# A change to a kernel

A Trainium2 kernel in raw Bass. Each change is traced through the code before it is run; then its result is given, and at the end why.

## The inputs

From the reference program:

~~~python
D_MODEL = 1024
BATCH = 1
SEQ = 1024
DEPTH = 2
CHUNK = 64
SSD_HEADS = 16
SSD_HEAD_DIM = 64
SSD_INNER = SSD_HEADS * SSD_HEAD_DIM
SSD_GROUPS = 2
SSD_STATE = 128
SSD_CONV = 4
SSD_CHUNK = CHUNK
SSD_CONV_DIM = SSD_INNER + 2 * SSD_GROUPS * SSD_STATE
SGU_BLOCK = 128
SGU_GROUPS = 8
SGU_WIDTH = 1024
SGU_GROUP_DIM = SGU_WIDTH // SGU_GROUPS
EVEN_IN = SSD_INNER + SSD_CONV_DIM + SSD_HEADS + 2 * SGU_WIDTH
EVEN_MIX = SSD_INNER + SGU_WIDTH
DIFF_HEADS = 8
DIFF_HEAD_DIM = 64
DIFF_V_DIM = 2 * DIFF_HEAD_DIM
DIFF_QK = DIFF_HEADS * 2 * DIFF_HEAD_DIM
Q_BLOCK = 128
D_FF = 4 * D_MODEL
DEEPNORM_ALPHA = (2 * DEPTH) ** 0.25
DEEPNORM_BETA = (8 * DEPTH) ** -0.25
N_EVEN = (DEPTH + 1) // 2
N_ODD = DEPTH // 2
LN_EPS = 1e-5
kernel_name = 'hybrid_ssd_sgu_diffattn_deepnorm'
~~~

## The kernel

This version passes the check below. Parts that the changes do not touch are left out, as marked.

~~~python
import math
from contextlib import ExitStack, contextmanager
import concourse.bass as bass
from concourse import mybir
F32 = mybir.dt.float32
F32R = mybir.dt.float32r
ALU = mybir.AluOpType
ACT = mybir.ActivationFunctionType
P = 128
D = 1024
SEQ = 1024
KT = D // P
TT = SEQ // P
HALF = 512
F_FF = 4 * D
HEADS = 16
HPT = 2
GROUPS = 2
TPG = KT // GROUPS
CONV = 4
CHUNK = 64
QK = D
SGU_G = 8
DIFF_H = 8
ALPHA = 4.0 ** 0.25
EPS = 1e-5
LAMBDA_INIT = 0.8 - 0.6 * math.exp(-0.3)
SCALE = 64 ** -0.5
NEG = -1e30
SHARED = 46400 // 4 + TT * D
COL_Z, COL_X = 0, D
COL_B = 2 * D
COL_C = COL_B + GROUPS * P
COL_DT = COL_C + GROUPS * P
COL_U = COL_DT + HEADS
COL_V = COL_U + D
N_DT, N_SSD = 0, 1
SSD_TILES = 2 + 2 * TPG
N_SGU = N_SSD + GROUPS * SSD_TILES
N_MLP0 = N_SGU + SGU_G
N_ATT = N_MLP0 + F_FF // P
N_MLP1 = N_ATT + 3 * DIFF_H
N_END = N_MLP1 + F_FF // P
Q_SSD = 0
Q_V = Q_SSD + KT
Q_SGU = Q_V + KT
Q_MLP0 = Q_SGU + SGU_G
Q_ATT = Q_MLP0 + F_FF // P
Q_MLP1 = Q_ATT + DIFF_H
Q_END = Q_MLP1 + F_FF // P
D_SSD = 0
D_SGU = D_SSD + KT // 2
D_MLP0 = D_SGU + SGU_G // 2
D_MLP1 = D_MLP0 + F_FF // P // 2
D_END = D_MLP1 + F_FF // P // 2
H_SGU = KT
H_MLP0 = H_SGU + SGU_G
H_MLP1 = H_MLP0 + F_FF // P
ROW_CW, ROW_CB, ROW_NW, ROW_SUB = 0, CONV * 12, CONV * 12 + 12, CONV * 12 + 20
ROWS = ROW_SUB + 1
SMALL = 11
DA, ACS, DT, DECAY, CHUNKDECAY = range(5)
ORDER = [7, 0, 6, 1, 5, 2, 4, 3]
BLOCKS = TT + 1
GROUP = ((0, 1, 6, 7), (2, 3, 4, 5))
UP_AT = {0: (0, 0), 1: (0, 1), 2: (1, 0), 3: (1, 1), 5: (2, 0), 7: (2, 1)}
UNITS = [(s, b) for gr in GROUP for s in gr for b in range(2)]
UNITS_AT = {0: (0, 0), 1: (0, 3), 2: (3, 6), 3: (6, 8), 4: (8, 10), 5: (10, 12), 6: (12, 14), 7: (14, 16)}
class Chain:
    def __init__(self, eng, sem):
        self.eng, self.sem, self.k, self.off = eng, sem, 0, 0
    def __call__(self, ins):
        ins.then_inc(self.sem, 1)
        self.k += 1
        self.eng.wait_ge(self.sem, self.off + self.k)
    @contextmanager
    def loop(self, times, steps):
        with self.eng.Fori(0, times) as i:
            off, k = self.off, self.k
            if steps:
                self.off = self.off + i * steps
            yield i
            assert self.k - k == steps, (self.k - k, steps)
            self.off, self.k = off, k + steps * times
class Index:
    def __init__(self, at, off=0, half=0):
        self.at, self.off, self.half = at, off, half
    def __add__(self, k):
        return Index(self.at + k, self.off, self.half)
    def count(self, k, per=1):
        return self.off * per + (self.at * per + k)
    @property
    def slot(self):
        return self.at % 2
    def filled(self):
        return self.half * 16 + 16 * (self.at // 2 + 1)
def build(nc, t, out):
    with ExitStack() as ctx:
        program(nc, ctx, t, out)
def program(nc, ctx, t, out):
    def sb(name, shape, dt=F32, at=None):
        return (at or ctx).enter_context(nc.sbuf_tensor(name, shape, dt))
    def sem(name):
        return ctx.enter_context(nc.semaphore(name))
    act_hi = sb("act_hi", [P, KT, SEQ], F32R)
    act_lo = sb("act_lo", [P, KT, SEQ], F32R)
# ... lines 107 to 112 left out
    wd_hi = sb("wd_hi", [P, 2, D], F32R)
    wd_lo = sb("wd_lo", [P, 2, D], F32R)
    ident = sb("ident", [P, P])
    ones = sb("ones", [P, P])
    feat = sb("feat", [P, ROWS])
    skip = sb("skip", [P, KT])
    stats = sb("stats", [P, 2, 2, 6])
    moments = sb("moments", [P, 2, 4])
    rms = sb("rms", [P, GROUPS, TT])
    lam = sb("lam", [P, 8])
    cols = sb("cols", [P, 8])
    spare = sb("spare", [P, 1])
    inv0 = sb("inv0", [P, 2, TT])
    ostat = sb("ostat", [P, 3, TT])
    def share(*tensors, at=None):
        at = at or ctx
        return [sb(name, shape, dt, at) for name, shape, dt in tensors]
    at = ExitStack()
    big, = share(("big", [P, TT, D], F32), at=at)
# ... lines 132 to 163 left out
    acc = sb("acc", [P, TT, D])
# ... lines 165 to 168 left out
    up_ps = [ctx.enter_context(nc.psum_tensor(f"up_ps{i}", [P, SEQ], F32)) for i in range(2)]
    dn_ps = [ctx.enter_context(nc.psum_tensor(f"dn_ps{i}", [P, SEQ], F32)) for i in range(2)]
# ... lines 171 to 173 left out
    acc_in = sem("acc_in")
# ... lines 175 to 183 left out
    dn_free = sem("dn_free")
    hid_rounded = sem("hid_rounded")
    hid_ready = sem("hid_ready")
    tr_done = sem("tr_done")
    tr_rounded = sem("tr_rounded")
    tr_split = sem("tr_split")
    acc_ready = sem("acc_ready")
    ln_in = sem("ln_in")
    ln_var = sem("ln_var")
    ln_std = sem("ln_std")
    ln_done = sem("ln_done")
    dve_step = sem("dve_step")
    act_step = sem("act_step")
    par_t = sem("par_t")
    feat_ready = sem("feat_ready")
# ... lines 199 to 233 left out
    v_evac = sem("v_evac")
# ... lines 235 to 253 left out
    du_free = sem("du_free")
# ... lines 255 to 272 left out
    def halves(x):
        return x.rearrange("p (b n) -> p b n", b=2)
    def eight(ps):
        return ps[:, :].rearrange("p (k n) -> p k n", k=KT)
    def mlp_load(eng, load, l, n0):
        with eng.Fori(0, F_FF // P // 2) as i:
            for u in range(2):
                load(Index(n0 + u, i * 2, i), t["mlp_w_up"][l], (i * 2 + u) * P)
    def mlp_strips(eng, strip, l, q0):
        with eng.Fori(0, F_FF // P // 2) as i:
            for u in range(2):
                strip(Index(q0 + u, i * 2, i), t["mlp_w_down"][l], i * 2 * P + u * P)
    def ln_load(eng, number, gname, bname, l):
        eng.wait_ge(ln_done, TT * number)
        eng.dma_start(gam[:, :], t[gname][l].partition_broadcast(P)).then_inc(ln_in, 16)
        eng.dma_start(bet[:, :], t[bname][l].partition_broadcast(P)).then_inc(ln_in, 16)
    def wait_piece(eng, p):
        if p % 4 == 3:
            eng.wait_ge(v_done, TT * (p // 4 + 1))
        else:
            eng.wait_ge(v_piece, p // 4 * 3 + p % 4 + 1)
    def ebuf(s):
        w = (s + 1) * P
        return slice(0, w) if s >= 4 else slice(BLOCKS * P - w, BLOCKS * P)
    def four(ps):
        return ps.rearrange("p (k n) -> p k n", k=4)
    def hid_group(hid, gr):
        pairs = hid[:, 0, :].rearrange("p (a n) -> p a n", n=2 * P)
        return pairs[:, 0:4:3, :] if gr == 0 else pairs[:, 1:3, :]
    def group_ps(ps, gr):
        return ps.rearrange("p (a n) -> p a n", n=2 * P)
    block = ctx.enter_context(nc.Block())
    @block.sync
    def _(sp_):
        def load(n, w, col):
            if n.at >= 2:
                sp_.wait_ge(wu_split, n.count(-1))
            sp_.dma_start(wu_raw[:, n.slot], w.rearrange("(k p) n -> p k n", p=P)[:, :, bass.ds(col, P)]
                          ).then_inc(wu_in[n.slot], 16)
        for i in range(4):
            sp_.dma_start(big[:, 2 * i:2 * i + 2, :], x_tok[:, 2 * i:2 * i + 2, :]).then_inc(x_in[i], 16)
        load(Index(N_DT), w_in, COL_DT)
        for g in range(GROUPS):
# ... lines 316 to 336 left out
        def strip(q, w, row):
            if q.at >= 2:
                pool.wait_ge(wd_split, q.count(-1))
            pool.dma_start(wd_raw[:, q.slot], w[bass.ds(row, P), :]).then_inc(wd_in[q.slot], 16)
# ... lines 341 to 351 left out
        for dst, src in small:
# ... lines 353 to 393 left out
        def att_strip(q, row):
            pool.wait_ge(wd_split, q.count(0))
            pool.dma_start(wd_raw[:, 0], w_out1[bass.ds(row, P), :]).then_inc(wd_in[q.slot], 16)
# ... lines 397 to 405 left out
    def _(pe):
        mm = nc.tensor.matmul
        def three(ps, hi, lo, mhi, mlo, start, stop):
            mm(ps, hi, mhi, start=start, stop=False)
            mm(ps, hi, mlo, start=False, stop=False)
            return mm(ps, lo, mhi, start=False, stop=stop)
        def up(n):
            pe.wait_ge(wu_split, n.count(1))
            for b in range(2):
                if n.at >= 2:
                    pe.wait_ge(up_free, n.count(b - 3, 2))
                for k in range(KT):
                    cut = slice(b * HALF, (b + 1) * HALF)
                    last = three(up_ps[n.slot][:, cut], wu_hi[:, n.slot, k, :], wu_lo[:, n.slot, k, :],
                                 act_hi[:, k, cut], act_lo[:, k, cut], k == 0, k == KT - 1)
                last.then_inc(up_done, 1)
        def down(d, width, q, h):
            pe.wait_ge(wd_split, q.count(width))
            for s in range(TT):
                if 8 * d.at + s >= 2:
                    pe.wait_ge(dn_free, d.count(s - 1, TT))
                for c in range(width):
                    if s == 0:
# ... lines 429 to 432 left out
                            cut = slice(b * HALF, (b + 1) * HALF)
                            last = mm(dn_ps[s % 2][:, cut], st[:, row, tok], mv[:, w, cut],
                                      start=(c == 0 and (st, mv) == (hid_hi, wd_hi)),
                                      stop=(c == width - 1 and st is hid_lo))
                last.then_inc(dn_done, 1)
        def transposes(src, number):
            for s in range(TT):
                if s >= 2:
                    pe.wait_ge(tr_split, TT * number + s - 1)
                if number == 0:
                    pe.wait_ge(x_in[s // 2], 16)
                else:
                    pe.wait_ge(ln_done, TT * number + s + 1)
                for k in range(KT):
                    last = nc.tensor.transpose(up_ps[s % 2][:, k * P:(k + 1) * P], src[:, s, k * P:(k + 1) * P],
                                               ident[:, :])
                last.then_inc(tr_done, 1)
            pe.wait_ge(tr_split, TT * (number + 1))
        pe.wait_ge(consts, 7)
        transposes(big, 0)
        pe.wait_ge(small_in, 16 * SMALL)
        nc.tensor.transpose(dn_ps[0][:, 0:ROWS], rows[:, :], ident[0:ROWS, 0:ROWS])
        pe.wait_ge(feat_ready, 1)
        nc.tensor.transpose(dn_ps[0][:, HALF:HALF + KT], d_rep[:, :], ident[0:KT, 0:KT]).then_inc(par_t, 1)
        up(Index(N_DT))
        pe.wait_ge(up_free, 2)
# ... lines 459 to 468 left out
        for g in range(GROUPS):
# ... lines 470 to 484 left out
            with pe.Fori(0, TPG) as j:
                J = Index(g * TPG, j)
                xn = Index(n + 2, j * 2, j)
                def running_sums(head, ps):
                    for c in range(TT):
                        last = mm(ps[:, c * P:(c + 1) * P], parj[:, c, DA, head:head + 1].broadcast_to([P, P]),
                                  upper[:, :], start=True, stop=True, skip_group_check=True)
                    last.then_inc(cum_done, 1)
# ... lines 493 to 573 left out
        def mlp(n0, q0, d0, h0):
            with pe.Fori(0, F_FF // P // 2) as i:
                for u in range(2):
                    up(Index(n0 + u, i * 2, i))
                down(Index(d0, i), 2, Index(q0, i * 2, i), Index(h0, i * 2))
# ... lines 579 to 583 left out
        def up_half(n, b):
            if b == 0:
                pe.wait_ge(wu_split, n.count(1))
            pe.wait_ge(up_free, n.count(b, 2))
            for k in range(KT):
                last = three(fill_ps, wu_hi[:, n.slot, k, :], wu_lo[:, n.slot, k, :],
                             act_hi[:, k, b * HALF:(b + 1) * HALF], act_lo[:, k, b * HALF:(b + 1) * HALF],
                             k == 0, k == KT - 1)
            last.then_inc(up_done, 1)
        def scores(parity, k):
            s = ORDER[k]
            width = (s + 1) * P
            (qh, ql), (kh, kl) = qs[parity], ks[parity]
            for m in range(2):
                d = slice(m * 64, (m + 1) * 64)
                for at in range(0, width, HALF):
                    cut = slice(at, min(at + HALF, width))
                    last = three(dn_ps[m][:, cut], qh[d, s * P:(s + 1) * P], ql[d, s * P:(s + 1) * P],
                                 kh[d, cut], kl[d, cut], True, True)
            last.then_inc(s_done, 1)
        def units(H, at, to):
            for x in range(at, to):
                s, b = UNITS[x]
                pe.wait_ge(du_free, H.count(x, 2 * TT)) if H.at or x else None
                for st, mv in ((hid_hi, wd_hi), (hid_hi, wd_lo), (hid_lo, wd_hi)):
                    last = mm(unit_ps, st[:, 0, s * P:(s + 1) * P], mv[:, 0, b * HALF:(b + 1) * HALF],
                              start=(mv is wd_hi and st is hid_hi), stop=(st is hid_lo))
                last.then_inc(du_done, 1)
        def sums_of_squares(H, gr):
            pe.wait_ge(osq_done, H.count(gr + 1, 2))
            for c in range(4):
                last = mm(unit_ps[:, c:c + 1], osq[:, c * P:(c + 1) * P], ones[:, 0:1], start=True, stop=True,
                          skip_group_check=True)
            last.then_inc(osum_done, 1)
        def head(H, parity, n, down, more):
            prev = H + -1
            for k in range(TT):
                s = ORDER[k]
                K = k
# ... lines 623 to 693 left out
        last_head = Index(DIFF_H - 1)
        pe.wait_ge(du_free, last_head.count(0, 2 * TT))
        sums_of_squares(last_head, 1)
        pe.wait_ge(os_dve, last_head.count(2, 2))
        pe.wait_ge(wd_split, Q_MLP1)
        units(last_head, 0, 2 * TT)
# ... lines 700 to 702 left out
    def _(act):
        fn = nc.scalar.activation
        def round_up_weights(n):
            act.wait_ge(wu_in[n.slot], n.filled())
            if n.at >= 2:
                act.wait_ge(up_done, n.count(-2, 2))
            fn(wu_hi[:, n.slot], wu_raw[:, n.slot], ACT.Copy).then_inc(wu_rounded, 1)
        def round_strip(q):
            act.wait_ge(wd_in[q.slot], q.filled())
            fn(wd_hi[:, q.slot], wd_raw[:, q.slot], ACT.Copy).then_inc(wd_rounded, 1)
        def round_act(number, s):
            act.wait_ge(tr_done, TT * number + s + 1)
            fn(act_hi[:, :, s * P:(s + 1) * P], eight(up_ps[s % 2]), ACT.Copy).then_inc(tr_rounded, 1)
        def deviation(number, s):
            act.wait_ge(ln_var, TT * number + s + 1)
            m = moments[:, s % 2, 2:3]
            fn(m, m, ACT.Sqrt).then_inc(ln_std, 1)
        round_up_weights(Index(N_DT))
        for s in range(TT):
            round_act(0, s)
        act.wait_ge(par_t, 1)
        act.wait_ge(lam_dve, 1)
        fn(lam[:, 0:2], lam[:, 0:2], ACT.Exp).then_inc(lam_act, 1)
        fn(feat[:, :], dn_ps[0][:, 0:ROWS], ACT.Copy)
        fn(skip[:, :], dn_ps[0][:, HALF:HALF + KT], ACT.Copy).then_inc(feat_done, 1)
        round_up_weights(Index(N_DT + 1))
        for b in range(2):
            act.wait_ge(up_done, b + 1)
            fn(dtT[:, b * HALF:(b + 1) * HALF], up_ps[0][0:HEADS, b * HALF:(b + 1) * HALF], ACT.Identity,
               bias=dtb[:, 0:1]).then_inc(up_free, 1)
        act.wait_ge(dt_tok, 1)
        fn(sp[:, 0, :], dn_ps[1][:, 0:P], ACT.Abs).then_inc(act_step, 1)
        act.wait_ge(act_step, 1)
        fn(sp[:, 1, :], sp[:, 0, :], ACT.Exp, scale=-1.0).then_inc(sp_act, 1)
        fn(a_row[:, :], a_row[:, :], ACT.Exp).then_inc(sp_act, 1)
        act.wait_ge(sp_dve, 1)
# ... lines 739 to 742 left out
        def conv_in(n, conv):
            for b in range(2):
                act.wait_ge(up_done, n.count(b + 1, 2))
                if b == 0 and conv.at >= 1:
                    act.wait_ge(conv_done, conv.count(0))
                fn(cin[:, CONV - 1 + b * HALF:CONV - 1 + (b + 1) * HALF], up_ps[n.slot][:, b * HALF:(b + 1) * HALF],
                   ACT.Copy).then_inc(up_free, 1)
        def silu_conv(conv, x):
            act.wait_ge(conv_done, conv.count(1))
            fn(x, x, ACT.Silu).then_inc(silu_done, 1)
        act.wait_ge(par_ready, 2)
        for g in range(GROUPS):
# ... lines 755 to 763 left out
            with act.Fori(0, TPG) as j:
                J = Index(g * TPG, j)
# ... lines 766 to 771 left out
                for head in range(HPT):
                    if head == 1:
                        for b in range(2):
                            act.wait_ge(up_done, (xn + 1).count(b + 1, 2))
                            fn(big[:, bass.ds(j + g * TPG, 1), b * HALF:(b + 1) * HALF],
                               up_ps[0][:, b * HALF:(b + 1) * HALF].unsqueeze(1), ACT.Silu).then_inc(up_free, 1)
                    act.wait_ge(cum_done, J.count(head + 1, HPT))
                    if head:
# ... lines 780 to 786 left out
        for j in range(KT):
            if j >= 2:
                act.wait_ge(ysq_used, j - 1)
            fn((mt, c_dec)[j % 2][:, :], big[:, j, :], ACT.Square).then_inc(ysq, 1)
        act.wait_ge(rms_var, 1)
        fn(rms[:, :, :], rms[:, :, :], ACT.Sqrt).then_inc(rms_std, 1)
        for c in range(2):
            round_strip(Index(Q_SSD + c))
        act.wait_ge(acc_in, 16)
        for s in range(TT):
            fn(acc[:, s, :], acc[:, s, :], ACT.Copy, scale=ALPHA).then_inc(acc_ready, 1)
        for m in range(KT // 2):
            if m:
                act.wait_ge(dn_done, TT * (D_SSD + m))
            for c in range(2):
                j = 2 * m + c
                if m:
                    round_strip(Index(Q_SSD + j))
                fn(hid_hi[:, c, :], big[:, j, :], ACT.Copy, scale=feat[:, ROW_NW + j:ROW_NW + j + 1]
                   ).then_inc(hid_rounded, 1)
        def v_out(b):
            for s in range(TT):
                act.wait_ge(v_done, b * TT + s + 1)
                ps = (up_ps, dn_ps)[s // 4][s % 4 // 2][:, (s % 2) * HALF:(s % 2 + 1) * HALF]
                fn(big[:, s, b * HALF:(b + 1) * HALF], ps, ACT.Gelu).then_inc(v_evac, 1)
        for p in range(KT):
            if p < 2:
                act.wait_ge(dn_done, TT * D_SGU)
            else:
                wait_piece(act, p - 2)
# ... lines 817 to 822 left out
        with act.Fori(0, SGU_G // 2) as i:
            for u in range(2):
                n = Index(N_SGU + u, i * 2, i)
                h = Index(KT + u, i * 2)
                round_up_weights(n + 1)
                act.wait_ge(dn_done, Index(D_SGU, i).count(0, TT))
                round_strip(Index(Q_SGU + u, i * 2, i))
                act.wait_ge(hid_ready, h.count(0))
# ... lines 831 to 834 left out
                act.wait_ge(uy_ready, Index(u, i * 2).count(1))
                fn(hid_hi[:, u, :], u_t[:, :], ACT.Copy).then_inc(hid_rounded, 1)
        def mlp(n0, q0, d0, h0, l):
            def turn(i, last):
                for u in range(2):
                    n = Index(n0 + u, i * 2, i)
                    h = Index(h0 + u, i * 2)
                    tile = Index(l * (F_FF // P) + u, i * 2)
                    if not (last and u):
                        round_up_weights(n + 1)
                    act.wait_ge(dn_done, Index(d0, i).count(0, TT))
                    round_strip(Index(q0 + u, i * 2, i))
                    act.wait_ge(hid_ready, h.count(0))
                    for b in range(2):
                        cut = slice(b * HALF, (b + 1) * HALF)
                        act.wait_ge(up_done, n.count(b + 1, 2))
                        fn(relu_h[:, b, :], up_ps[n.slot][:, cut], ACT.Relu).then_inc(up_free, 1)
                        act.wait_ge(up_free, n.count(b + 1, 2))
                        fn(hid_hi[:, u, cut], relu_h[:, b, :], ACT.Square).then_inc(sq_rounded, 1)
            turns = F_FF // P // 2
            with act.Fori(0, turns - l) as i:
                turn(i, False)
            if l:
                turn(turns - 1, True)
        def norm(number):
            deviation(number, 0)
            for s in range(TT):
                if s + 1 < TT:
                    deviation(number, s + 1)
                if number < 4:
                    round_act(number, s)
                    fn(acc[:, s, :], acc[:, s, :], ACT.Copy, scale=ALPHA).then_inc(acc_ready, 1)
        norm(1)
        mlp(N_MLP0, Q_MLP0, D_MLP0, H_MLP0, 0)
        norm(2)
        pt_ps, o_ps = up_ps[0][:, 0:HALF], up_ps[0][:, HALF:SEQ]
        fill_ps = up_ps[1][:, 0:HALF]
        def half_out(n, c, b, parity):
            if c < 2:
                act.wait_ge(up_done, (n + c).count(b + 1, 2))
                fn((qs, ks)[c][parity][0][:, b * HALF:(b + 1) * HALF], fill_ps, ACT.Copy).then_inc(qkv_rounded, 1)
        def weights(H, k, parity):
            act.wait_ge(negmax, H.count(k + 1, TT))
            for m in range(2):
                e = e01[:, m, ebuf(ORDER[k])]
                last = fn(e, e, ACT.Exp, bias=cols[:, 2 + m:3 + m], scale=SCALE, accum_out=cols[:, 4 + m:5 + m])
            last.then_inc(e_done, 1)
        def group_out(H, gr):
            act.wait_ge(o_done, H.count(gr + 1, 2))
            fn(osq, o_ps, ACT.Square).then_inc(osq_done, 1)
            fn(hid_group(hid_hi, gr), group_ps(o_ps, gr), ACT.Copy, scale=feat[:, ROW_SUB:ROW_SUB + 1]
               ).then_inc(hid_rounded_att, 1)
        def deviations(H):
            act.wait_ge(os_ready, H.count(1))
            fn(ostat[:, 1, :], ostat[:, 1, :], ACT.Sqrt).then_inc(os_std, 1)
# ... lines 890 to 919 left out
        def round_att_strip(H):
            q = Index(Q_ATT + H.at, H.off, H.half)
            act.wait_ge(wd_in[q.slot], q.filled())
            fn(wd_hi[:, 0], wd_raw[:, 0], ACT.Copy).then_inc(wd_rounded, 1)
# ... lines 924 to 933 left out
        last_head = Index(DIFF_H - 1)
        head(last_head, 1, Index(N_MLP1), True, False, True)
        group_out(last_head, 1)
        deviations(last_head)
        act.wait_ge(du_done, last_head.count(0, 2 * TT))
        round_att_strip(last_head)
        norm(3)
# ... lines 941 to 943 left out
    def _(dve):
        ts, tt, stt = nc.vector.tensor_scalar, nc.vector.tensor_tensor, nc.vector.scalar_tensor_tensor
        step = Chain(dve, dve_step)
        def split_up_weights(n):
            dve.wait_ge(wu_rounded, n.count(1))
            tt(wu_lo[:, n.slot], wu_raw[:, n.slot], wu_hi[:, n.slot], ALU.subtract).then_inc(wu_split, 1)
        def split_strip(q):
            dve.wait_ge(wd_rounded, q.count(1))
            tt(wd_lo[:, q.slot], wd_raw[:, q.slot], wd_hi[:, q.slot], ALU.subtract).then_inc(wd_split, 1)
        def split_act(number, s):
            dve.wait_ge(tr_rounded, TT * number + s + 1)
            cut = slice(s * P, (s + 1) * P)
            tt(act_lo[:, :, cut], eight(up_ps[s % 2]), act_hi[:, :, cut], ALU.subtract).then_inc(tr_split, 1)
        def add_down(d, scale=None):
            for s in range(TT):
                dve.wait_ge(dn_done, d.count(s + 1, TT))
                if d.at:
                    dve.wait_ge(dn_free, d.count(s - TT + 1, TT))
                if scale is None:
                    ins = tt(acc[:, s, :], dn_ps[s % 2][:, :], acc[:, s, :], ALU.add)
                else:
                    ins = stt(acc[:, s, :], dn_ps[s % 2][:, :], scale(s), acc[:, s, :], ALU.mult, ALU.add)
                ins.then_inc(dn_free, 1)
        def norm(number, src, gain, bias):
            def variance(s):
                m = moments[:, s % 2]
                for b in range(2):
                    last = nc.vector.bn_stats(stats[:, s % 2, b, :], src[:, s, b * HALF:(b + 1) * HALF])
                step(last)
                step(nc.vector.bn_aggr(m[:, 0:2], stats[:, s % 2].rearrange("p b c -> p (b c)")))
                ts(m[:, 2:3], m[:, 1:2], EPS, None, ALU.add).then_inc(ln_var, 1)
            if number:
                dve.wait_ge(*{1: (dn_free, TT * D_MLP0), 2: (dn_free, TT * D_MLP1), 3: (du_free, 2 * TT * DIFF_H),
                               4: (dn_free, TT * D_END)}[number])
            else:
                dve.wait_ge(v_evac, 2 * TT)
            variance(0)
            dve.wait_ge(ln_in, 32 * (number + 1))
            for s in range(TT):
                if s + 1 < TT:
                    variance(s + 1)
                m = moments[:, s % 2]
                dve.wait_ge(ln_std, TT * number + s + 1)
                step(nc.vector.reciprocal(m[:, 3:4], m[:, 2:3]))
                step(ts(src[:, s, :], src[:, s, :], m[:, 0:1], m[:, 3:4], ALU.subtract, ALU.mult))
                step(tt(src[:, s, :], src[:, s, :], gain[:, :], ALU.mult))
                tt(src[:, s, :], src[:, s, :], bias[:, :], ALU.add).then_inc(ln_done, 1)
                if s and 0 < number < 4:
                    split_act(number, s - 1)
            if 0 < number < 4:
                split_act(number, TT - 1)
        dve.wait_ge(small_in, 16 * SMALL)
        for i in range(2):
            last = nc.vector.tensor_tensor_reduce(lrow[:, 2 * i, :], lrow[:, 2 * i, :], lrow[:, 2 * i + 1, :], 1.0, 0.0,
                                                  ALU.mult, ALU.add, lam[:, i:i + 1])
# ... lines 999 to 1009 left out
        dve.wait_ge(sp_act, 1)
        ts(one_e, e, 1.0, None, ALU.add).then_inc(sp_dve, 1)
        dve.wait_ge(sp_dve, 1)
        step(ts(rest, one_e, -1.0, None, ALU.add))
# ... lines 1014 to 1021 left out
        def ch(x):
            return x.rearrange("p (c h) -> p c h", h=HEADS)
# ... lines 1024 to 1032 left out
        def feature_params(tile):
            step(nc.vector.tensor_copy(parf[:, 0:CONV + 1], feat[:, 0:ROW_NW].rearrange("p (k f) -> p k f", f=12)
                                       [:, :, bass.ds(tile, 1)].squeeze(2)))
        def conv(n, x):
            dve.wait_ge(up_free, n.count(2, 2))
            step(ts(x, cin[:, 0:SEQ], parf[:, 0:1], parf[:, CONV:CONV + 1], ALU.mult, ALU.add))
            for k in range(1, CONV):
                ins = stt(x, cin[:, k:k + SEQ], parf[:, k:k + 1], x, ALU.mult, ALU.add)
                step(ins) if k < CONV - 1 else ins.then_inc(conv_done, 1)
        dve.wait_ge(par_ready, 2)
        step(nc.vector.memset(cin[:, 0:CONV - 1], 0.0))
        for g in range(GROUPS):
# ... lines 1045 to 1054 left out
            with step.loop(TPG, 11) as j:
                J = Index(g * TPG, j)
# ... lines 1057 to 1065 left out
                for head in range(HPT):
# ... lines 1067 to 1074 left out
                    if head == 0:
# ... lines 1076 to 1083 left out
                        for c in range(2, TT):
                            for hh in range(HPT):
                                hs = slice(hh * 64, (hh + 1) * 64)
                                ins = stt(state[:, c, hs], state[:, c - 1, hs],
                                          parj[:, c - 1, CHUNKDECAY, hh:hh + 1],
                                          up_ps[1][:, (c - 1) * P + hh * 64:(c - 1) * P + (hh + 1) * 64],
                                          ALU.mult, ALU.add)
                            step(ins) if c < TT - 1 else ins.then_inc(scan_done, 1)
                    dve.wait_ge(mexp_done, J.count(head + 1, HPT))
                    tt(mt[:, :], mt[:, :], cb[:, :], ALU.mult)
                    dve.wait_ge(cexp_done, J.count(head + 1, HPT))
                    tt(c_dec[:, :], c_dec[:, :], cT[:, :], ALU.mult).then_inc(mc_ready, 1)
                dve.wait_ge(y_done, J.count(HPT, HPT))
                stt(xsT[:, :], xsT[:, :], parf[:, 5:6], up_ps[0][:, :], ALU.mult, ALU.add).then_inc(y_read, 1)
                dve.wait_ge(y_read, J.count(g + 2))
                dve.wait_ge(up_free, (xn + 1).count(2, 2))
                y = big[:, bass.ds(j + g * TPG, 1), :].squeeze(1)
                tt(y, y, xsT[:, :], ALU.mult).then_inc(yg_ready, 1)
        dve.wait_ge(ysq_used, KT)
        ts(rms[:, :, :].rearrange("p g s -> p (g s)"), dn_ps[0][:, 0:GROUPS * TT], 1.0 / (TPG * P), EPS,
           ALU.mult, ALU.add).then_inc(rms_var, 1)
        dve.wait_ge(rms_std, 1)
        nc.vector.reciprocal(rms[:, :, :], rms[:, :, :]).then_inc(rms_ready, 1)
        dve.wait_ge(rms_ready, 1)
        for m in range(KT // 2):
            for c in range(2):
# ... lines 1110 to 1112 left out
                stt(hid_lo[:, c, :], big[:, j, :], feat[:, ROW_NW + j:ROW_NW + j + 1], hid_hi[:, c, :],
                    ALU.mult, ALU.subtract).then_inc(hid_ready, 1)
            if m == 0:
                dve.wait_ge(acc_ready, TT)
            add_down(Index(D_SSD + m), lambda s: rms[:, m // 2, s:s + 1])
        for p in range(KT):
            split_strip(Index(Q_V + p))
        norm(0, big, vgam, vbet)
        step(nc.vector.memset(wsT[64:P, 0:64], 0.0))
        with dve.Fori(0, SGU_G // 2) as i:
            for u in range(2):
                n = Index(N_SGU + u, i * 2, i)
                g = Index(u, i * 2)
                split_up_weights(n + 1)
                split_strip(Index(Q_SGU + u, i * 2, i))
                dve.wait_ge(ws_t, g.count(1))
                nc.vector.tensor_copy(wsT[0:64, :], dn_ps[0][0:64, 0:P])
                nc.vector.tensor_copy(wsT[64:P, 64:P], dn_ps[0][64:P, 64:P]).then_inc(ws_ready, 1)
                dve.wait_ge(up_free, n.count(2, 2))
                dve.wait_ge(mix_done, g.count(1))
                tt(u_t[:, :], u_t[:, :], dn_ps[1][:, :], ALU.mult).then_inc(uy_ready, 1)
                dve.wait_ge(hid_rounded, Index(KT + u, i * 2).count(1))
                tt(hid_lo[:, u, :], u_t[:, :], hid_hi[:, u, :], ALU.subtract).then_inc(hid_ready, 1)
            add_down(Index(D_SGU, i))
        norm(1, acc, gam, bet)
        def mlp(n0, q0, d0, l):
            dve.wait_ge(acc_ready, TT * (1 + n0_round[n0]))
            def turn(i, last):
                for u in range(2):
                    n = Index(n0 + u, i * 2, i)
                    tile = Index(l * (F_FF // P) + u, i * 2)
                    if not (last and u):
                        split_up_weights(n + 1)
                    split_strip(Index(q0 + u, i * 2, i))
                    for b in range(2):
                        cut = slice(b * HALF, (b + 1) * HALF)
                        dve.wait_ge(up_free, n.count(b + 1, 2))
                        tt(sq_h[:, b, :], relu_h[:, b, :], relu_h[:, b, :], ALU.mult).then_inc(sq_done, 1)
                        dve.wait_ge(sq_done, tile.count(b + 1, 2))
                        dve.wait_ge(sq_rounded, tile.count(b + 1, 2))
                        ins = tt(hid_lo[:, u, cut], sq_h[:, b, :], hid_hi[:, u, cut], ALU.subtract)
                    ins.then_inc(hid_ready, 1)
                add_down(Index(d0, i))
            turns = F_FF // P // 2
            with dve.Fori(0, turns - l) as i:
                turn(i, False)
            if l:
                turn(turns - 1, True)
        n0_round = {N_MLP0: 1, N_MLP1: 3}
        mlp(N_MLP0, Q_MLP0, D_MLP0, 0)
        norm(2, acc, gam, bet)
        dve.wait_ge(tab_iota, 1)
        step(ts(e01[:, 0, 0:SEQ], tab[:, :], -0.5 / SCALE, None, ALU.mult))
        step(stt(tab[:, :], tab[:, :], 0.5 / SCALE, e01[:, 0, 0:SEQ], ALU.mult, ALU.min))
# ... lines 1167 to 1169 left out
        def half_out(n, H, c, b, parity):
            cut = slice(b * HALF, (b + 1) * HALF)
            if c < 2:
                hi, lo = (qs, ks)[c][parity]
                dve.wait_ge(qkv_rounded, H.count(2 * c + b + 1, 4))
                tt(lo[:, cut], fill_ps, hi[:, cut], ALU.subtract).then_inc(up_free, 1)
            else:
                dve.wait_ge(up_done, (n + c).count(b + 1, 2))
                nc.vector.tensor_copy(vT[:, cut], fill_ps).then_inc(up_free, 1)
        def biased(H, k):
            w = (ORDER[k] + 1) * P
            dve.wait_ge(s_done, H.count(k + 1, TT))
            nc.vector.memset(spare[:, :], 0.0)
            for m in range(2):
                last = nc.vector.tensor_tensor_reduce(e01[:, m, ebuf(ORDER[k])], dn_ps[m][:, 0:w], tab[:, SEQ - w:SEQ],
                                                      1.0, -3e38, ALU.add, ALU.max, cols[:, m:m + 1])
            last.then_inc(s_biased, 1)
            dve.wait_ge(s_biased, H.count(k + 1, TT))
            ts(cols[:, 2:4], cols[:, 0:2], -SCALE, None, ALU.mult).then_inc(negmax, 1)
        def combine(H, k, parity):
            s = ORDER[k]
            dve.wait_ge(e_done, H.count(k + 1, TT))
            nc.vector.reciprocal(inv0[:, parity, s:s + 1], cols[:, 4:5])
            step(nc.vector.reciprocal(cols[:, 6:7], cols[:, 5:6]))
            step(stt(cols[:, 7:8], cols[:, 4:5], lam[:, 3:4], cols[:, 6:7], ALU.mult, ALU.mult))
            stt(e01[:, 0, ebuf(s)], e01[:, 1, ebuf(s)], cols[:, 7:8], e01[:, 0, ebuf(s)], ALU.mult, ALU.add
                ).then_inc(attn_ready, 1)
        def group_lo(H, gr):
            dve.wait_ge(hid_rounded_att, H.count(gr + 1, 2))
            stt(hid_group(hid_lo, gr), group_ps(o_ps, gr), feat[:, ROW_SUB:ROW_SUB + 1], hid_group(hid_hi, gr),
                ALU.mult, ALU.subtract).then_inc(o_read, 1)
        def group_sums(H, gr, parity):
            at = 4 * gr
            dve.wait_ge(osum_done, H.count(gr + 1, 2))
            for lo in range(2):
                g2 = GROUP[gr][2 * lo]
                step(tt(ostat[:, 0, g2:g2 + 2], unit_ps[:, 2 * lo:2 * lo + 2], inv0[:, parity, g2:g2 + 2], ALU.mult))
                last = tt(ostat[:, 0, g2:g2 + 2], ostat[:, 0, g2:g2 + 2], inv0[:, parity, g2:g2 + 2], ALU.mult)
            last.then_inc(os_dve, 1)
        def factors(H, parity):
            dve.wait_ge(os_dve, H.count(2, 2))
            ts(ostat[:, 1, :], ostat[:, 0, :], 1.0 / P, EPS, ALU.mult, ALU.add).then_inc(os_ready, 1)
            dve.wait_ge(os_std, H.count(1))
            step(nc.vector.reciprocal(ostat[:, 1, :], ostat[:, 1, :]))
            step(stt(ostat[:, 2, :], ostat[:, 1, :], 1.0 - LAMBDA_INIT, inv0[:, parity, :], ALU.mult, ALU.mult))
        def units(H, at, to):
            for x in range(at, to):
                s, b = UNITS[x]
                cut = slice(b * HALF, (b + 1) * HALF)
                dve.wait_ge(du_done, H.count(x + 1, 2 * TT))
                if H.at:
                    dve.wait_ge(du_free, (H + -1).count(x + 1, 2 * TT))
                stt(acc[:, s, cut], unit_ps, ostat[:, 2, s:s + 1], acc[:, s, cut], ALU.mult, ALU.add
                    ).then_inc(du_free, 1)
        def split_att_strip(H):
            dve.wait_ge(wd_rounded, Index(Q_ATT + H.at, H.off).count(1))
            tt(wd_lo[:, 0], wd_raw[:, 0], wd_hi[:, 0], ALU.subtract).then_inc(wd_split, 1)
# ... lines 1227 to 1276 left out
        combine(Index(0), 0, 0)
        dve.wait_ge(acc_ready, 3 * TT)
        head(Index(0), 0, Index(N_ATT + 3), False, True, False)
        with step.loop(DIFF_H // 2 - 1, 46) as i:
            for u in range(2):
                head(Index(1 + u, i * 2), 1 - u, Index(N_ATT + 6 + 3 * u, i * 6, i * 3), True, True, True)
        last_head = Index(DIFF_H - 1)
        head(last_head, 1, Index(N_MLP1), True, False, True)
        group_lo(last_head, 1)
        group_sums(last_head, 1, 1)
        factors(last_head, 1)
        split_att_strip(last_head)
        units(last_head, 0, 2 * TT)
        norm(3, acc, gam, bet)
        mlp(N_MLP1, Q_MLP1, D_MLP1, 1)
        norm(4, acc, gam, bet)
_INS = ['x', 'even_w_in', 'even_conv_w', 'even_conv_b', 'even_dt_bias', 'even_a_log', 'even_d', 'even_ssd_norm_w',
        'even_sgu_ln_g', 'even_sgu_ln_b', 'even_sgu_w', 'even_sgu_b', 'even_w_out', 'odd_w_qkv', 'odd_lambda_q1',
        'odd_lambda_k1', 'odd_lambda_q2', 'odd_lambda_k2', 'odd_subln_w', 'odd_w_out', 'ln_mix_g', 'ln_mix_b',
        'ln_ffn_g', 'ln_ffn_b', 'mlp_w_up', 'mlp_w_down']
def kernel(**inputs):
# ... lines 1298 to 1302 left out
    for name in _INS:
        a = np.ascontiguousarray(inputs[name])
        arrays[f"in_{name}"] = a
        aps[name] = nc.dram_tensor(f"in_{name}", a.shape, mybir.dt.from_np(a.dtype), kind="ExternalInput").ap()
    out = nc.dram_tensor("out", arrays["in_x"].shape, F32, kind="ExternalOutput").ap()
# ... lines 1308 to 1311 left out
~~~

## The check

Each version is built for the chip and then run in the instruction-level simulator with its race detector on. The run must end, and the outputs must be finite and agree with the reference within bounds. A version can fail by a data race, a semaphore race, a deadlock, NaN or inf, wrong values, a read of memory that it has not written, or a refusal by the build. The simulator fills memory that was never written with NaN and refuses most reads of bytes that still belong to an earlier tile.

## Change 1, to the kernel above

~~~diff
--- before.py
+++ after.py
@@ -116,8 +116,8 @@
     ones = sb("ones", [P, P])
     feat = sb("feat", [P, ROWS])
     skip = sb("skip", [P, KT])
-    stats = sb("stats", [P, 2, 2, 6])
-    moments = sb("moments", [P, 2, 4])
+    stats = sb("stats", [P, TT, 2, 6])
+    moments = sb("moments", [P, TT, 4])
     rms = sb("rms", [P, GROUPS, TT])
     lam = sb("lam", [P, 8])
     cols = sb("cols", [P, 8])
@@ -189,6 +189,7 @@
     tr_split = sem("tr_split")
     acc_ready = sem("acc_ready")
     ln_in = sem("ln_in")
+    stats_done = sem("stats_done")
     ln_var = sem("ln_var")
     ln_std = sem("ln_std")
     ln_done = sem("ln_done")
@@ -286,6 +287,8 @@
         eng.wait_ge(ln_done, TT * number)
         eng.dma_start(gam[:, :], t[gname][l].partition_broadcast(P)).then_inc(ln_in, 16)
         eng.dma_start(bet[:, :], t[bname][l].partition_broadcast(P)).then_inc(ln_in, 16)
+    def ln_order(number):
+        return [s for gr in GROUP for s in gr] if number == 3 else list(range(TT))
     def wait_piece(eng, p):
         if p % 4 == 3:
             eng.wait_ge(v_done, TT * (p // 4 + 1))
@@ -436,15 +439,15 @@
                                       stop=(c == width - 1 and st is hid_lo))
                 last.then_inc(dn_done, 1)
         def transposes(src, number):
-            for s in range(TT):
-                if s >= 2:
-                    pe.wait_ge(tr_split, TT * number + s - 1)
+            for x, s in enumerate(ln_order(number)):
+                if x >= 2:
+                    pe.wait_ge(tr_split, TT * number + x - 1)
                 if number == 0:
                     pe.wait_ge(x_in[s // 2], 16)
                 else:
-                    pe.wait_ge(ln_done, TT * number + s + 1)
+                    pe.wait_ge(ln_done, TT * number + x + 1)
                 for k in range(KT):
-                    last = nc.tensor.transpose(up_ps[s % 2][:, k * P:(k + 1) * P], src[:, s, k * P:(k + 1) * P],
+                    last = nc.tensor.transpose(up_ps[x % 2][:, k * P:(k + 1) * P], src[:, s, k * P:(k + 1) * P],
                                                ident[:, :])
                 last.then_inc(tr_done, 1)
             pe.wait_ge(tr_split, TT * (number + 1))
@@ -710,12 +713,13 @@
         def round_strip(q):
             act.wait_ge(wd_in[q.slot], q.filled())
             fn(wd_hi[:, q.slot], wd_raw[:, q.slot], ACT.Copy).then_inc(wd_rounded, 1)
-        def round_act(number, s):
-            act.wait_ge(tr_done, TT * number + s + 1)
-            fn(act_hi[:, :, s * P:(s + 1) * P], eight(up_ps[s % 2]), ACT.Copy).then_inc(tr_rounded, 1)
-        def deviation(number, s):
-            act.wait_ge(ln_var, TT * number + s + 1)
-            m = moments[:, s % 2, 2:3]
+        def round_act(number, x):
+            act.wait_ge(tr_done, TT * number + x + 1)
+            s = ln_order(number)[x]
+            fn(act_hi[:, :, s * P:(s + 1) * P], eight(up_ps[x % 2]), ACT.Copy).then_inc(tr_rounded, 1)
+        def deviation(number, x):
+            act.wait_ge(ln_var, TT * number + x + 1)
+            m = moments[:, ln_order(number)[x], 2:3]
             fn(m, m, ACT.Sqrt).then_inc(ln_std, 1)
         round_up_weights(Index(N_DT))
         for s in range(TT):
@@ -792,9 +796,6 @@
         fn(rms[:, :, :], rms[:, :, :], ACT.Sqrt).then_inc(rms_std, 1)
         for c in range(2):
             round_strip(Index(Q_SSD + c))
-        act.wait_ge(acc_in, 16)
-        for s in range(TT):
-            fn(acc[:, s, :], acc[:, s, :], ACT.Copy, scale=ALPHA).then_inc(acc_ready, 1)
         for m in range(KT // 2):
             if m:
                 act.wait_ge(dn_done, TT * (D_SSD + m))
@@ -804,6 +805,10 @@
                     round_strip(Index(Q_SSD + j))
                 fn(hid_hi[:, c, :], big[:, j, :], ACT.Copy, scale=feat[:, ROW_NW + j:ROW_NW + j + 1]
                    ).then_inc(hid_rounded, 1)
+            if m == 0:
+                act.wait_ge(acc_in, 16)
+                for s in range(TT):
+                    fn(acc[:, s, :], acc[:, s, :], ACT.Copy, scale=ALPHA).then_inc(acc_ready, 1)
         def v_out(b):
             for s in range(TT):
                 act.wait_ge(v_done, b * TT + s + 1)
@@ -857,12 +862,11 @@
             if l:
                 turn(turns - 1, True)
         def norm(number):
-            deviation(number, 0)
-            for s in range(TT):
-                if s + 1 < TT:
-                    deviation(number, s + 1)
-                if number < 4:
-                    round_act(number, s)
+            for x in range(TT):
+                deviation(number, x)
+            if number < 4:
+                for x, s in enumerate(ln_order(number)):
+                    round_act(number, x)
                     fn(acc[:, s, :], acc[:, s, :], ACT.Copy, scale=ALPHA).then_inc(acc_ready, 1)
         norm(1)
         mlp(N_MLP0, Q_MLP0, D_MLP0, H_MLP0, 0)
@@ -950,11 +954,22 @@
         def split_strip(q):
             dve.wait_ge(wd_rounded, q.count(1))
             tt(wd_lo[:, q.slot], wd_raw[:, q.slot], wd_hi[:, q.slot], ALU.subtract).then_inc(wd_split, 1)
-        def split_act(number, s):
-            dve.wait_ge(tr_rounded, TT * number + s + 1)
+        def split_act(number, x):
+            dve.wait_ge(tr_rounded, TT * number + x + 1)
+            s = ln_order(number)[x]
             cut = slice(s * P, (s + 1) * P)
-            tt(act_lo[:, :, cut], eight(up_ps[s % 2]), act_hi[:, :, cut], ALU.subtract).then_inc(tr_split, 1)
-        def add_down(d, scale=None):
+            tt(act_lo[:, :, cut], eight(up_ps[x % 2]), act_hi[:, :, cut], ALU.subtract).then_inc(tr_split, 1)
+        def half_stats(s, b, src):
+            nc.vector.bn_stats(stats[:, s, b, :], src[:, s, b * HALF:(b + 1) * HALF]).then_inc(stats_done, 1)
+        def variance(number, x, src, first=0):
+            s = ln_order(number)[x]
+            m = moments[:, s]
+            for b in range(first, 2):
+                half_stats(s, b, src)
+            dve.wait_ge(stats_done, 2 * (TT * number + x + 1) if number else TT + x + 1)
+            step(nc.vector.bn_aggr(m[:, 0:2], stats[:, s].rearrange("p b c -> p (b c)")))
+            ts(m[:, 2:3], m[:, 1:2], EPS, None, ALU.add).then_inc(ln_var, 1)
+        def add_down(d, scale=None, norm=None):
             for s in range(TT):
                 dve.wait_ge(dn_done, d.count(s + 1, TT))
                 if d.at:
@@ -964,32 +979,22 @@
                 else:
                     ins = stt(acc[:, s, :], dn_ps[s % 2][:, :], scale(s), acc[:, s, :], ALU.mult, ALU.add)
                 ins.then_inc(dn_free, 1)
+                if norm and s:
+                    dve.wait_ge(dn_free, d.count(s, TT))
+                    variance(norm, s - 1, acc)
+            if norm:
+                dve.wait_ge(dn_free, d.count(TT, TT))
+                variance(norm, TT - 1, acc)
         def norm(number, src, gain, bias):
-            def variance(s):
-                m = moments[:, s % 2]
-                for b in range(2):
-                    last = nc.vector.bn_stats(stats[:, s % 2, b, :], src[:, s, b * HALF:(b + 1) * HALF])
-                step(last)
-                step(nc.vector.bn_aggr(m[:, 0:2], stats[:, s % 2].rearrange("p b c -> p (b c)")))
-                ts(m[:, 2:3], m[:, 1:2], EPS, None, ALU.add).then_inc(ln_var, 1)
-            if number:
-                dve.wait_ge(*{1: (dn_free, TT * D_MLP0), 2: (dn_free, TT * D_MLP1), 3: (du_free, 2 * TT * DIFF_H),
-                               4: (dn_free, TT * D_END)}[number])
-            else:
-                dve.wait_ge(v_evac, 2 * TT)
-            variance(0)
             dve.wait_ge(ln_in, 32 * (number + 1))
-            for s in range(TT):
-                if s + 1 < TT:
-                    variance(s + 1)
-                m = moments[:, s % 2]
-                dve.wait_ge(ln_std, TT * number + s + 1)
-                step(nc.vector.reciprocal(m[:, 3:4], m[:, 2:3]))
-                step(ts(src[:, s, :], src[:, s, :], m[:, 0:1], m[:, 3:4], ALU.subtract, ALU.mult))
-                step(tt(src[:, s, :], src[:, s, :], gain[:, :], ALU.mult))
-                tt(src[:, s, :], src[:, s, :], bias[:, :], ALU.add).then_inc(ln_done, 1)
-                if s and 0 < number < 4:
-                    split_act(number, s - 1)
+            for x, s in enumerate(ln_order(number)):
+                m = moments[:, s]
+                dve.wait_ge(ln_std, TT * number + x + 1)
+                nc.vector.reciprocal(m[:, 3:4], m[:, 2:3])
+                step(stt(src[:, s, :], src[:, s, :], m[:, 0:1], gain[:, :], ALU.subtract, ALU.mult))
+                stt(src[:, s, :], src[:, s, :], m[:, 3:4], bias[:, :], ALU.mult, ALU.add).then_inc(ln_done, 1)
+                if x and 0 < number < 4:
+                    split_act(number, x - 1)
             if 0 < number < 4:
                 split_act(number, TT - 1)
         dve.wait_ge(small_in, 16 * SMALL)
@@ -1117,9 +1122,16 @@
             add_down(Index(D_SSD + m), lambda s: rms[:, m // 2, s:s + 1])
         for p in range(KT):
             split_strip(Index(Q_V + p))
+            if p > KT // 2:
+                for s in range((p - 5) * 3, min((p - 4) * 3, TT)):
+                    dve.wait_ge(v_evac, s + 1)
+                    half_stats(s, 0, big)
+        for s in range(TT):
+            dve.wait_ge(v_evac, TT + s + 1)
+            variance(0, s, big, 1)
         norm(0, big, vgam, vbet)
         step(nc.vector.memset(wsT[64:P, 0:64], 0.0))
-        with dve.Fori(0, SGU_G // 2) as i:
+        def sgu(i, norm):
             for u in range(2):
                 n = Index(N_SGU + u, i * 2, i)
                 g = Index(u, i * 2)
@@ -1133,15 +1145,18 @@
                 tt(u_t[:, :], u_t[:, :], dn_ps[1][:, :], ALU.mult).then_inc(uy_ready, 1)
                 dve.wait_ge(hid_rounded, Index(KT + u, i * 2).count(1))
                 tt(hid_lo[:, u, :], u_t[:, :], hid_hi[:, u, :], ALU.subtract).then_inc(hid_ready, 1)
-            add_down(Index(D_SGU, i))
+            add_down(Index(D_SGU, i), norm=norm)
+        with dve.Fori(0, SGU_G // 2 - 1) as i:
+            sgu(i, None)
+        sgu(SGU_G // 2 - 1, 1)
         norm(1, acc, gam, bet)
         def mlp(n0, q0, d0, l):
             dve.wait_ge(acc_ready, TT * (1 + n0_round[n0]))
-            def turn(i, last):
+            def turn(i, last=False):
                 for u in range(2):
                     n = Index(n0 + u, i * 2, i)
                     tile = Index(l * (F_FF // P) + u, i * 2)
-                    if not (last and u):
+                    if not (last and u and l):
                         split_up_weights(n + 1)
                     split_strip(Index(q0 + u, i * 2, i))
                     for b in range(2):
@@ -1152,12 +1167,11 @@
                         dve.wait_ge(sq_rounded, tile.count(b + 1, 2))
                         ins = tt(hid_lo[:, u, cut], sq_h[:, b, :], hid_hi[:, u, cut], ALU.subtract)
                     ins.then_inc(hid_ready, 1)
-                add_down(Index(d0, i))
+                add_down(Index(d0, i), norm=2 + 2 * l if last else None)
             turns = F_FF // P // 2
-            with dve.Fori(0, turns - l) as i:
-                turn(i, False)
-            if l:
-                turn(turns - 1, True)
+            with dve.Fori(0, turns - 1) as i:
+                turn(i)
+            turn(turns - 1, last=True)
         n0_round = {N_MLP0: 1, N_MLP1: 3}
         mlp(N_MLP0, Q_MLP0, D_MLP0, 0)
         norm(2, acc, gam, bet)
@@ -1286,7 +1300,13 @@
         group_sums(last_head, 1, 1)
         factors(last_head, 1)
         split_att_strip(last_head)
-        units(last_head, 0, 2 * TT)
+        for x in range(TT):
+            units(last_head, 2 * x, 2 * x + 2)
+            if x:
+                dve.wait_ge(du_free, last_head.count(2 * x, 2 * TT))
+                variance(3, x - 1, acc)
+        dve.wait_ge(du_free, 2 * TT * DIFF_H)
+        variance(3, TT - 1, acc)
         norm(3, acc, gam, bet)
         mlp(N_MLP1, Q_MLP1, D_MLP1, 1)
         norm(4, acc, gam, bet)
~~~

### Trace

1. The hunks in order.
- `stats` and `moments` grow from 2 rows to TT=8 rows.
- A semaphore `stats_done` is added.
- `ln_order(number)` is added: GROUP order for 3, 0..7 otherwise.
- PE `transposes`: position x drives `tr_split`, `ln_done` and `up_ps[x % 2]`, and s picks the row.
- ACT `round_act` and `deviation` take x, and `moments` is indexed by row.
- ACT: the `acc` scaling moves behind the m==0 `hid_hi` writes.
- ACT `norm`: all deviations come first, then rounding.
- DVE: `half_stats` and a new `variance`; `add_down` gains `norm`; `norm` loses its variances and first waits and uses two `stt`.
- DVE, norm 0: statistics are spread over the strip loop.
- DVE: the last SGU turn and the last MLP turn are peeled.
- DVE: the last head's units are interleaved with `variance(3, ...)`.

2. Space. `stats` goes from 96 to 384 bytes and `moments` from 32 to 128, so +384 bytes per partition. Printed tensors: `act_hi`, `act_lo` 65536; `wd_hi`, `wd_lo` 16384. The code's names imply `wu_raw/hi/lo` 24576, `wd_raw` 8192 and `hid_hi/lo` 16384, which gives 131072. If the phase-shared part is SHARED = 46400 + 32768 = 79168, the sum is 210240. Small tensors after the change: ident and ones 1024, feat 276, skip 32, stats 384, moments 128, rms 64, lam 32, cols 32, spare 4, inv0 64, ostat 96 = 2136. Total 212376 against about 212,800 (about 208 KiB, the usable size the Trainium skill's SBUF page gives), about 400 to spare. Lines 107-112, 132-163 and 165-168 are not shown, so this total is an inference and some risk stays.

3. `stats_done` counts. Norm 0: the strip loop calls `half_stats(s, 0, big)` at p=5 for s=0..2, p=6 for 3..5, and p=7 for 6..min(9,8)-1=7. That is 8 increments. `variance(0, s, big, 1)` adds one each and waits for TT+x+1: 9 at x=0, 16 at x=7. Norm 1, x=0: two more make 18, and the wait is 2*(8+0+1)=18. Norm 3, middle x=4: 48+10=58 against 2*(24+5)=58. Norm 4, x=7: 80 against 2*40=80. Only DVE increments it, so no other increment can satisfy a wait.

4. Can the new `v_evac` waits at p=5 block? `dve.wait_ge(v_evac, s + 1)` needs ACT's `v_out(0)`, whose place is in lines 817-822. ACT at p=6 first runs `wait_piece(act, 4)`, so PE must have finished piece 4, the first of b=1. `v_out` shows b=1 in the same eight PSUM banks as b=0, so piece 4 needs those evacuated, and `v_out(0)` sits before p=6. It needs `v_done` 1..8 from pieces 0..3, whose strips DVE split at p=0..3. DVE waits only after `split_strip` of p=5, so no cycle forms. Each wait for s+1 covers exactly the Gelu write of `big[:, s, 0:512]`; `v_out(1)` writes columns 512 up. For the second half, TT+s+1 is that write's count.

5. Norm 0 deviations on ACT are also in the hidden lines. Before the change DVE waited for `v_evac` 16 before any variance, so ACT must run `v_out(1)` before a deviation can finish. That order also satisfies the weaker waits now. `ln_order(0)[x]` is x.

6. `add_down` with norm. Last SGU turn: `Index(D_SGU, 3)` has at=4, off=3, so count(k,8)=56+k. Tile s adds `dn_free` number 57+s. Before `variance(1, s - 1, acc)` the wait is 56+s, the write of row s-1. At s=1: 57, row 0. At s=4: 60, row 3. The tail waits 64 for row 7, equal to the removed TT*D_MLP0 = 64. MLP0 last: Index(8,15) gives 184+k, tail 192 = TT*D_MLP1. MLP1 last: Index(24,15), tail 320 = TT*D_END. All removed waits return.

7. Peeling. SGU runs `Fori(0, 3)` and then `sgu(3, 1)`; `split_up_weights(n + 1)` stays unconditional. MLP0 runs 15 turns and then `turn(15, last=True)` with `not (last and u and l)`; l=0 keeps the split of n+1. For l=1 the final split is skipped as before, matching ACT's `not (last and u)`. `norm=2 + 2 * l` gives 2 and 4. Inside `sgu` the parameter `norm` hides the function, but it is only passed on as an integer. No `step` falls inside a plain `Fori`, and the `step.loop` counts 11 and 46 see no new step.

8. Norm 3 order. UNITS visits rows 0,1,6,7,2,3,4,5, two halves each, and `ln_order(3)` is the same list. `units(last_head, 2x, 2x+2)` then waits `du_free` 112+2x. At x=1: 114, both halves of row 0. At x=3: 118, covering row 6, which is `ln_order(3)[2]`. The tail waits 128, row 5. PE, ACT and DVE all map x to the same s, and `act_hi`, `act_lo` columns use s. Could a transpose overwrite `unit_ps` early? `ln_done` of norm 3 rises only after `du_free` reached 128, so every unit read is finished.

9. Same-engine hazards in the new `norm`. `nc.vector.reciprocal(m[:, 3:4], ...)` has no increment; its reader is the second `stt`. Between them `step(stt(...))` waits for completion of an instruction behind it in the queue. The Trainium skill calls VectorE strict FIFO and says one intervening DVE op or a semaphore removes the stale scalar read. The first `stt` reads only `m[:, 0:1]`, stepped back in `variance`, so it does not touch the reciprocal's output. The second reads `src` after the step wait. `bn_aggr` follows the `stats_done` wait; the `ts` follows a step.

10. Operands of `stt`: tensor, [P,1] scalar, tensor, all F32 in SBUF from partition 0, so they share a start quadrant. The value is ((x-mean)*gain)*rstd + bias, algebraically the old one.

11. Reuse of rows. Norm n+1 writes `moments[:, s]` and `stats[:, s]` long after norm n. The last `stt` of norm n reads `m[:, 3:4]` and increments `ln_done`. For norms 1 to 3 the later `split_act` waits reach back through PE's `ln_done` wait. For norm 0 the stepped `memset` of `wsT` follows in the queue. ACT's Sqrt writes were waited for through `ln_std`.

12. ACT's new `norm`. Eight deviations wait for `ln_var` 8*number+1..+8. All eight come from `add_down` or the unit loop, where DVE waits only on PE and itself once the hidden tiles are rounded. DVE then sees `ln_std`; PE gets `ln_done` x+1; ACT rounds x; DVE splits x-1 after starting x. PE at x=2 needs `tr_split` for x=0, issued by DVE right after row 1 of the order. No cycle. `acc` scaling of row s follows `tr_done` for x, so the transpose has read it.

13. Moved scaling in the SSD. DVE at m==0 needs `hid_rounded`, then `acc_ready` 8. ACT now supplies them in that order and blocks on `dn_done` only from m=1 on. PE needs `hid_ready`, which arrives earlier. DVE's `add_down` still waits for all eight scalings. The `down` body and the `acc` load's guard are partly unseen; nothing printed makes that DMA depend on later ACT work.

14. Weighing. Counts, orders and hazards close. The riskiest new access is `variance(3, x - 1, acc)` reading rows during the units; `dve.wait_ge(du_free, last_head.count(2 * x, 2 * TT))` closes it, with matching lists. What remains is the 384 bytes in a nearly full SBUF and the unseen lines. The forecast is a pass.

Verdict before the run: it passes the check (chance of passing: 88 in 100).

### Result

The version passed the check.

## Why change 1 passed

A near version failed with a data race:

~~~text
RaceCondition: Single-core race (core 0)
READ(stats) without proper synchronization with prior op WRITE(stats) which is DVE instruction #494, but this READ is only synchronized with DVE instructions through #491.
Prior Instruction I-7121 : DVE BNStats wait:S[v_evac]>=9 out=[dt.float32@stats_set+6:[[96, 128], [1, 6]]] in=[dt.float32@big_set+512:[[8192, 128], [1, 512]]]  update:S[stats_done]++1
Current Instruction I-7123 : DVE BNStatsAggregate wait:S[stats_done]>=2 out=[dt.float32@moments_set:[[32, 128], [1, 2]]] in=[dt.float32@stats_set:[[96, 128], [1, 12]]]  update:S[dve_step]++1
~~~

From that version to this one:

~~~diff
--- before.py
+++ after.py
@@ -967,5 +967,5 @@
             for b in range(first, 2):
                 half_stats(s, b, src)
-            dve.wait_ge(stats_done, 2 * (TT * number + x + 1))
+            dve.wait_ge(stats_done, 2 * (TT * number + x + 1) if number else TT + x + 1)
             step(nc.vector.bn_aggr(m[:, 0:2], stats[:, s].rearrange("p b c -> p (b c)")))
             ts(m[:, 2:3], m[:, 1:2], EPS, None, ALU.add).then_inc(ln_var, 1)
@@ -1129,6 +1129,5 @@
         for s in range(TT):
             dve.wait_ge(v_evac, TT + s + 1)
-            half_stats(s, 1, big)
-            variance(0, s, big, 2)
+            variance(0, s, big, 1)
         norm(0, big, vgam, vbet)
         step(nc.vector.memset(wsT[64:P, 0:64], 0.0))
~~~

The place most likely to break is norm 0, whose statistics are taken in two passes. The strip loop runs `half_stats(s, 0, big)` for all eight rows, so `stats_done` stands at 8 before any `variance`. `variance(0, s, big, 1)` adds one increment per row, so the write of row x's second half is increment 9+x. The wait `2 * (TT * number + x + 1) if number else TT + x + 1` asks for exactly that.

The near version asked for 2(x+1) in norm 0: 2 at x=0, short of 9, and equal to the needed count only at x=7 (16). At x=0 the first-half increments already meet it. The message shows this: I-7121, the BNStats after `S[v_evac]>=9`, writes `stats_set+6`, and I-7123, the aggregate reading all 12 values, waits only for `S[stats_done]>=2`. The second differing place only moves the second half's BNStats inside `variance`; order and count stay the same.

For norms 1 to 4 each earlier norm left 16 increments, so 2(8·number+x+1) is exact. The deciding rule comes from the message: a DVE read of what an earlier DVE instruction wrote needs a wait that covers the writer, or an explicit drain between them. The Trainium skill agrees, on its VectorE page: DRAIN does not make a same-engine read-after-write safe.

On a chip. No chip run of this version is shown, and a pass in the simulator leaves that open.

The trace in hindsight. The forecast was right. Step 3 decided it, by giving 9 at x=0 and 16 at x=7 for norm 0; recounted, both hold, as do 18, 58 and 80. None of the steps fails. Step 3's closing reason, that only DVE increments `stats_done`, does not close the risk alone: DVE's own eight first halves satisfied the near version's wait at x=0. The counts close it. Step 14 ranked the norm 3 reads as riskiest, while the near version broke in norm 0. Step 2 rested on inferred sizes, and steps 4, 5 and 13 partly on left-out lines; the pass settles space, the absence of deadlock and the `acc` load for the simulator.

To carry over. When half of a statistic's writes move ahead of the rest under one counting semaphore, recount each wait for that phase: increments already issued for other rows can satisfy a formula that assumes two per row in sequence.
